# A change to a kernel

A Trainium2 kernel in raw Bass. Each change is traced through the code before it is run; then its result is given, and at the end why.

## The inputs

From the reference program:

~~~python
D_MODEL = 1024
BATCH = 1
SEQ = 256
DEPTH = 2
GRID_W = 64
CTX_LEN = 256
N_MIXERS = 2
EXPAND = 2
D_INNER = EXPAND * D_MODEL
HG_HEAD_DIM = 128
HG_HEADS = D_INNER // HG_HEAD_DIM
HG_CHUNK = 32
N_HG_LAYERS = (DEPTH + 1) // 2
MLA_NOPE_DIM = 128
MLA_ROPE_DIM = 64
MLA_V_DIM = 128
MLA_HEADS = D_INNER // MLA_V_DIM
MLA_Q_RANK = D_MODEL // 4
MLA_KV_RANK = D_MODEL // 8
MLA_SCALE = (MLA_NOPE_DIM + MLA_ROPE_DIM) ** -0.5
N_MLA_LAYERS = DEPTH // 2
ROPE_THETA = 10000.0
ROPE_AXIS_DIM = MLA_ROPE_DIM // 2
Q_BLOCK = 128
NORM_EPS = 1e-6
N_Q_HEADS = 8
N_KV_HEADS = 2
HEAD_DIM = 64
Q_PER_KV = N_Q_HEADS // N_KV_HEADS
ATTN_WIDTH = N_Q_HEADS * HEAD_DIM
KV_WIDTH = N_KV_HEADS * HEAD_DIM
WINDOW = 128
BLOCK = 128
ROPE_BASE = 10000.0
POOL_GROUPS = 4
POOL_GROUP_DIM = 64
POOL_WIDTH = POOL_GROUPS * POOL_GROUP_DIM
POOL_WINDOWS = (2, 4, 8, 16)
FOURIER_GROUPS = 4
FOURIER_GROUP_DIM = 64
FOURIER_WIDTH = FOURIER_GROUPS * FOURIER_GROUP_DIM
N_BRANCHES = 3
D_FF = 2816
def setup_inputs(seed=0):
    out = dict(first_inputs(seed))
    for name, value in second_inputs(seed + 1).items():
        if name != "x":
            out[name + "_2"] = value
    return out
def setup_inputs(seed=0):
    import zlib
    import numpy as np
    out = dict(_drawn_inputs(seed))
    spreads = {}
    factors = {'mla_qa_norm': 2.774,
     'ctx_2': 4.292,
     'norm_mix_2': 8.0,
     'norm_ffn_2': 8.0,
     'attn_sink_2': 8.0,
     'pool_scale_2': 8.0}
    for name, (base, spread) in spreads.items():
        noise = np.random.default_rng([zlib.crc32(name.encode()), seed]).standard_normal(out[name].shape)
        drawn = base * np.exp(spread * noise) if base else spread * noise
        out[name] = __import__('jax').numpy.asarray(drawn.astype(out[name].dtype))
    for name, factor in factors.items():
        out[name] = (out[name] * factor).astype(out[name].dtype)
    return out
~~~

## The kernel

This version passes the check below. Parts that the changes do not touch are left out, as marked.

~~~python
import concourse.bass as bass
from concourse import mybir
from contextlib import ExitStack, contextmanager
import numpy as np
D = 1024
KT = D // 128
CTX = 256
LAT = 256
T = CTX + LAT
NG = T // 128
EPS = 1e-6
HG_HEADS = 16
PAIRS = HG_HEADS // 2
# ... lines 14 to 16 left out
MLA_HEADS = 16
QB_W = 192
# ... lines 19 to 22 left out
D_FF = 2816
FT = D_FF // 128
# ... lines 25 to 31 left out
def raised(n):
    return n + 1
# ... lines 34 to 56 left out
class Ring:
# ... lines 58 to 78 left out
    def wait_loaded(self, eng, name, j, turn):
        s = self.stages[name]
        eng.wait_ge(self.loaded[j], s["loads"][j] + 16 * s["parts"][j] * (turn + 1))
    def fill(self, sp, name, copies):
        s = self.stages[name]
        def turn_of(t, first):
            for j in range(s["slots"]):
                need = s["need"][j] if first else s["first"] + s["slots"] * (t - 1) + j + 1
                if not first or need:
                    wait_apart(sp, self.used, need)
                for dst, src in copies(j, t):
                    sp.dma_start(dst, src).then_inc(self.loaded[j], 16)
# ... lines 91 to 94 left out
def build(nc, w, const, out):
    F32, I32 = mybir.dt.float32, mybir.dt.int32
    ALU, ACT, AX = mybir.AluOpType, mybir.ActivationFunctionType, mybir.AxisListType.X
    V, S, PE = nc.vector, nc.scalar, nc.tensor
    ctx = ExitStack()
    with ctx:
# ... lines 101 to 104 left out
        ps = ctx.enter_context(nc.psum_tensor("ps", [128, 8, 512], F32))[:, :, :]
# ... lines 106 to 108 left out
        xT = sb("xT", KT * T).rearrange("p (k t) -> p k t", k=KT)
        hT = sb("hT", KT * T).rearrange("p (k t) -> p k t", k=KT)
        ring_mem = sb("ring_mem", Ring.WORDS)
        ident = sb("ident", 128)
        ones = {n: sb(f"ones{n}", 128) for n in (1024, 256, 128)}
        VEC = 520
        vecs = sb("vecs", VEC)
        COND, PRE, POST, MIX, FFN, FINAL, OG, QAG, KVG, PSC, ADAB, MODB, CONV = (
            0, 32, 48, 64, 80, 96, 104, 105, 107, 108, 112, 160, 256)
        sil = sb("sil", 32)
# ... lines 119 to 135 left out
        x_in = at(4 * D).rearrange("p (g d) -> p g d", g=4)
        v_in = [at(128) for _ in range(6)]
        at = Place()
        oz = at(HG_HEADS * T).rearrange("p (h t) -> p h t", h=HG_HEADS)
# ... lines 140 to 156 left out
        ozm = at(MLA_HEADS * LAT).rearrange("p (h t) -> p h t", h=MLA_HEADS)
# ... lines 158 to 199 left out
        hid = at(FT * T).rearrange("p (f t) -> p f t", f=FT)
# ... lines 201 to 205 left out
        x_loaded, ctx2_loaded, vec_loaded, tab_loaded, msk_loaded = sem("x_loaded"), sem("ctx2_loaded"), sem("vec_loaded"), sem("tab_loaded"), sem("msk_loaded")
        dve_step, act_step, pool_step = sem("dve_step"), sem("act_step"), sem("pool_step")
        vec_turned, vec_ready, x_turned, x_copied = sem("vec_turned"), sem("vec_ready"), sem("x_turned"), sem("x_copied")
        rows_kept, mod_turned, coef_ready = sem("rows_kept"), sem("mod_turned"), sem("coef_ready")
        sig_c, sil_ready = sem("sig_c"), sem("sil_ready")
# ... lines 211 to 213 left out
        proj_full, act_freed, dve_freed, sig_ready = sem("proj_full"), sem("act_freed"), sem("dve_freed"), sem("sig_ready")
# ... lines 215 to 217 left out
        kt_full, kt_free, st_full, st_ready, o_full, o_squared, ms_full, rt_ready, o_ready = (
            sem("kt_full"), sem("kt_free"), sem("st_full"), sem("st_ready"), sem("o_full"), sem("o_squared"),
            sem("ms_full"), sem("rt_ready"), sem("o_ready"))
        y_kept, x_added = sem("y_kept"), sem("x_added")
# ... lines 222 to 229 left out
        mg_full, gates_ready, mg_read, y_ready, out_full = (
            sem("mg_full"), sem("gates_ready"), sem("mg_read"), sem("y_ready"), sem("out_full"))
        tap_ready, conv_ready, sf_ready, hid_ready = sem("tap_ready"), sem("conv_ready"), sem("sf_ready"), sem("hid_ready")
        o_turned, out_kept, out_stored = sem("o_turned"), sem("out_kept"), sem("out_stored")
        ring = Ring(ring_mem, loaded, strips_used)
# ... lines 235 to 240 left out
        ring.stage("mla_b", 2, 1280, PAIRS // 2, [5, 5])
        ring.stage("mla_out", 4, 2048, 2, [1] * 4)
        for l in range(2):
# ... lines 244 to 250 left out
            ring.stage(f"up{l}", 2, 2048, FT // 2, [2] * 2)
            ring.stage(f"down{l}", 4, FT * 128, 2, [1] * 4)
        NORMS = [("hg_pre", 8), ("hg_post", 8), ("mla_pre", 8), ("qa", 2), ("kva", 1), ("mla_post", 8),
# ... lines 254 to 256 left out
        HNORMS = [("hg_pre", 2), ("mla_pre", 2), ("mix0", 2), ("ffn0", 2), ("mix1", 2), ("ffn1", 1)]
        h_no = {name: n for n, (name, _) in enumerate(HNORMS)}
        h_base = {name: 8 * sum(p for _, p in HNORMS[:n]) for n, (name, _) in enumerate(HNORMS)}
        mod_turn = {"ada0": 0, "ada1": 2, "mod0": 4, "mod1": 8}
        h_end = {name: h_base[name] + 8 * p for name, p in HNORMS}
        def norm_scalar(act, name, src, sq, n, between=lambda: None):
            k_n = dict(NORMS)[name]
            for k in range(k_n):
                S.activation(sq(k), src(k), ACT.Square).then_inc(squared, 1)
            between()
            act.wait_ge(stat_summed, norm_no[name] + 1)
            if norm_no[name]:
                act.wait_ge(normed, sq_base[name])
            S.activation(root[:, 0:n], ps[:, STAT, 0:n], ACT.Sqrt, bias=eps).then_inc(root_ready, 1)
# ... lines 271 to 283 left out
        def normed_vector(name, src, c0, c1):
            for k in range(8):
                V.tensor_tensor(hT[:, k, c0:c1], src(k), rstd[:, 0:c1 - c0], ALU.mult).then_inc(normed, 1)
        def rows_scalar(act, name, first, end):
            def turn(t):
                for g in range(3):
                    wait_strip(act, name, 2 * g + 1, t)
                    S.activation(mod_rows[0:2, g % 2 * 512:g % 2 * 512 + 512], ps[0:2, 3 + g, :], ACT.Copy).then_inc(rows_kept, 1)
            if end - first == 1:
                turn(first)
            else:
                with act.Fori(first, end) as t:
                    turn(t)
        def modulate_scalar(act, name, shift, halves):
            act.wait_ge(coef_ready, h_no[name] + 1)
            for k in range(8):
                act.wait_ge(normed, sq_base[name] + k + 1)
                for c in halves:
                    cols = slice(c * 256, c * 256 + 256)
                    S.activation(hT[:, k, cols], hT[:, k, cols], ACT.Identity, scale=coef[:, k, c:c + 1],
# ... lines 304 to 306 left out
        rows = lambda ap: ap.rearrange("(k p) -> k p", p=128)
# ... lines 308 to 310 left out
        VSRC = [((0, 0, 8), rows(w["c_ctx"])), ((0, 8, 16), rows2(w["c"])), ((0, 16, 24), rows(w["c_ctx_2"])),
                ((0, 24, 32), rows2(w["c_2"])), ((0, 32, 48), rows2(w["norm_pre"])), ((0, 48, 64), rows2(w["norm_post"])),
                ((0, 64, 80), rows2(w["norm_mix_2"])), ((0, 80, 96), rows2(w["norm_ffn_2"])), ((0, 96, 104), rows(w["norm_final_2"])),
                ((0, 104, 105), w["hg_o_norm"]), ((0, 105, 107), rows2(w["mla_qa_norm"])), ((0, 107, 108), w["mla_kva_norm"]),
                ((0, 108, 112), rows2(w["pool_scale_2"])), ((1, 0, 48), rows2(w["ada_b"])), ((2, 0, 96), rows2(w["b_mod_2"]))]
        VSRC += [((3 + n, 0, 88), conv[88 * n:88 * n + 88, :]) for n in range(3)]
        N_VEC = len(VSRC) + 1
# ... lines 318 to 322 left out
        block = ctx.enter_context(nc.Block())
        wk = {n: w[n].rearrange("l (k p) n -> l p k n", p=128) for n in
              ("ada_w", "hg_w_in", "hg_w_out", "mla_w_in", "mla_w_qb", "mla_w_kvb", "mla_w_out", "w_mod_2", "w_in_2",
               "w_br_pool_2", "w_br_four_2", "w_out_2", "w_up_2", "w_down_2")}
        def strip(name, j, k):
            return ring.slot(name, j).rearrange("p (k n) -> p k n", k=k)
        HG_ORDER = (2, 3, 0, 4, 1)
        @block.sync
# ... lines 331 to 336 stand in the diff
            ring.fill(sp, "hg_out", lambda j, t: [(strip("hg_out", j, 16), wk["hg_w_out"][0][:, :, bass.ds(t * 512 + j * 128, 128)])])
            ring.fill(sp, "ada1", lambda j, t: [(strip("ada1", j, 8), wk["ada_w"][1][:, :, bass.ds(t * 1536 + j * 256, 256)])])
            mw = wk["mla_w_in"][0]
            ring.fill(sp, "mla_a", lambda j, t: [(strip("mla_a", 0, 8), mw[:, :, 0:256])] if j == 0 else
                      [(strip("mla_a", 1, 8)[:, :, 0:192], mw[:, :, 256:448]),
                       (strip("mla_a", 1, 8)[:, :, 192:256], mw[:, :, 384:448])])
            ring.fill(sp, "mla_z", lambda j, t: [(strip("mla_z", j, 8), mw[:, :, bass.ds(t * 1024 + j * 256 + 448, 256)])])
            def mla_b(j, t):
# ... lines 345 to 348 left out
                for k in range(2):
                    src = wk["mla_w_qb"][0][:, k, bass.ds(pair * (2 * QB_W), 2 * QB_W)].rearrange("p (h c) -> p h c", h=2)
                    out_ += [(nope[:, k], src[:, :, 0:128]), (rope[:, k], src[:, :, 128:192])]
                return out_ + [(ring.slot("mla_b", j)[:, 768:1280], wk["mla_w_kvb"][0][:, 0, bass.ds(pair * (2 * KVB_W), 2 * KVB_W)])]
            ring.fill(sp, "mla_b", mla_b)
            ring.fill(sp, "mla_out", lambda j, t: [(strip("mla_out", j, 16), wk["mla_w_out"][0][:, :, bass.ds(t * 512 + j * 128, 128)])])
            for l in range(2):
                if l == 0:
                    ring.fill(sp, "mod0", lambda j, t: [(strip("mod0", j, 8), wk["w_mod_2"][0][:, :, bass.ds(t * 1536 + j * 256, 256)])])
                def w_in(j, t):
                    s = strip(f"in{l}", j, 8)
# ... lines 360 to 364 left out
                ring.fill(sp, f"in{l}", w_in)
                if l == 0:
                    ring.fill(sp, "mod1", lambda j, t: [(strip("mod1", j, 8), wk["w_mod_2"][1][:, :, bass.ds(t * 1536 + j * 256, 256)])])
                def merge(j, t):
                    if j < 3:
                        return [(strip(f"merge{l}", j, 8), wk["w_in_2"][l][:, :, bass.ds(t * 256 + (1280 + j * 1024), 256)])]
                    s = strip(f"merge{l}", 3, 8)
# ... lines 372 to 375 left out
                ring.fill(sp, f"merge{l}", merge)
                ring.fill(sp, f"out{l}", lambda j, t: [(strip(f"out{l}", j, 8), wk["w_out_2"][l][:, :, j * 256:j * 256 + 256])])
                ring.fill(sp, f"up{l}", lambda j, t: [
                    (strip(f"up{l}", j, 8)[:, :, 0:128], wk["w_up_2"][l][:, :, bass.ds((t * 2 + j) * 128, 128)]),
                    (strip(f"up{l}", j, 8)[:, :, 128:256], wk["w_up_2"][l][:, :, bass.ds((t * 2 + j) * 128 + D_FF, 128)])])
                ring.fill(sp, f"down{l}", lambda j, t: [(strip(f"down{l}", j, FT), wk["w_down_2"][l][:, :, bass.ds(t * 512 + j * 128, 128)])])
            for g in range(4):
                sp.wait_ge(out_kept, g + 1)
            sp.dma_start(out[0].rearrange("(g p) d -> p g d", p=128), o_out).then_inc(out_stored, 16)
            sp.wait_ge(out_stored, 16)
# ... lines 386 to 392 left out
        def mods_tensor(pe, name, cond, first, end):
            def turned(g, t):
                pe.wait_ge(rows_kept, t * 3 + (mod_turn[name] * 3 + g + 1))
                for m in range(4):
                    col = t * 24 + (g * 8 + m * 2) if isinstance(t, int) else bass.ds(t * 24 + (g * 8 + m * 2), 2)
                    PE.matmul(ps[:, 6, col:col + 2] if isinstance(t, int) else ps[:, 6, col],
                              mod_rows[0:2, g % 2 * 512 + m * 128:g % 2 * 512 + m * 128 + 128], ident[0:2, 0:2],
                              start=True, stop=True).then_inc(mod_turned, 1)
            def turn(t):
                for j in range(6):
                    ring.wait_loaded(pe, name, j, t)
                    wj = strip(name, j, 8)
                    for k in range(8):
                        mm = PE.matmul(ps[0:2, 3 + j // 2, (j % 2) * 256:(j % 2) * 256 + 256], view(sil, (8, 2), at=cond + k), wj[:, k, :],
# ... lines 407 to 416 left out
        def hg_project_tensor(pe, i, idx):
# ... lines 418 to 422 left out
            if idx in (0, 1):
                if not first_turn:
                    pe.wait_ge(act_freed, i * 6 - 1 + idx)
            elif idx in (2, 3):
                pe.wait_ge(act_freed, i * 6 + idx - 1)
            elif idx in (4, 5):
                pe.wait_ge(act_freed, i * 6 + idx - 1)
# ... lines 430 to 433 left out
            if j < 4:
                for k in range(8):
                    if first_turn and idx == 0:
                        wait_h(pe, "hg_pre", k)
                    mm = PE.matmul(bank, wj[:, k, m * 128:m * 128 + 128], hT[:, k, :], start=k == 0, stop=k == 7)
# ... lines 439 to 442 left out
            else:
                for g in range(2):
                    tok = (2 * m + g) * 128
                    for k in range(8):
                        mm = PE.matmul(bank[:, g * 256:g * 256 + 256], hT[:, k, tok:tok + 128], wj[:, k, :],
# ... lines 448 to 457 left out
        LV = (3, 4)
        KTB = (2, 5)
        STB = (3, 4, 2)
# ... lines 461 to 463 left out
        def hg_scores_tensor(pe, i, term):
            if term == 0:
                pe.wait_ge(unpacked, i + 1)
                if not (isinstance(i, int) and i == 0):
                    pe.wait_ge(rt_ready, raised(i * 2))
# ... lines 469 to 480 left out
        def hg_turn_tensor(pe, i):
            pe.wait_ge(merged, i * LEVELS + LEVELS)
            for n in range(4):
# ... lines 484 to 486 left out
                for u in range(4):
                    c = d * PC + (half * 4 + u) * 128
                    mm = PE.transpose(ps[:, KTB[n % 2], u * 128:u * 128 + 128], Kw[:, c:c + 128], ident)
# ... lines 490 to 520 left out
        def hg_core_after(pe, i, idx):
            if idx == 0:
                hg_scores_tensor(pe, i, 0)
            if idx < 7:
                hg_scores_tensor(pe, i, idx + 1)
            if idx == 7:
                hg_turn_tensor(pe, i)
            if idx == 8:
                hg_states_tensor(pe, i)
# ... lines 530 to 543 stand in the diff
            with pe.Fori(1, ring.stages[name]["turns"]) as t:
                turn(t, True)
        def wait_strip(eng, name, j, t):
            s = ring.stages[name]
            eng.wait_ge(strips_used, t * s["slots"] + (s["first"] + j + 1))
        def mla_in_tensor(pe):
            ring.wait_loaded(pe, "mla_a", 0, 0)
            wj = strip("mla_a", 0, 8)
            for m in range(2):
                for k in range(8):
                    if m == 0:
                        wait_h(pe, "mla_pre", k)
                    mm = PE.matmul(ps[:, 0, m * 256:m * 256 + 256], wj[:, k, m * 128:m * 128 + 128], hT[:, k, CTX:T],
# ... lines 557 to 559 left out
            wj = strip("mla_a", 1, 8)
            for m in range(2):
                for k in range(8):
                    mm = PE.matmul(ps[:, 1 + m, :], wj[:, k, m * 128:m * 128 + 128], hT[:, k, :], start=k == 0, stop=k == 7)
            strip_used(mm)
            with pe.Fori(0, 2) as t:
                for j in range(4):
                    ring.wait_loaded(pe, "mla_z", j, t)
                    pe.wait_ge(z_kept, raised(t * 4 + j))
                    wj = strip("mla_z", j, 8)
                    for m in range(2):
                        for k in range(8):
                            mm = PE.matmul(ps[:, 3 + j % 2, m * 256:m * 256 + 256], wj[:, k, m * 128:m * 128 + 128],
                                           hT[:, k, CTX:T], start=k == 0, stop=k == 7)
# ... lines 574 to 579 left out
        def mla_pairs_tensor(pe):
            pe.wait_ge(qj_ready, 1)
            with pe.Fori(0, PAIRS // 2) as t:
                for j in range(2):
# ... lines 584 to 588 left out
                    pe.wait_ge(pt_kept, raised(p * 4))
# ... lines 590 to 599 left out
                    for g in range(NG):
# ... lines 601 to 614 left out
                    for c in range(4):
                        pe.wait_ge(p_ready, p * 4 + c + 1)
                        if c >= 2:
                            pe.wait_ge(pt_kept, raised(p * 4 + c - 1))
                        for g in range(NG):
                            mm = PE.transpose(ps[:, 4 + c % 2, g * 128:g * 128 + 128], Pm[:, c, g * 128:g * 128 + 128], ident)
                        mm.then_inc(pt_full, 1)
                    pe.wait_ge(pv_kept, raised(p))
                    for hd in range(2):
                        pe.wait_ge(pt_kept, raised(p * 4 + 2 * hd + 2))
                        for g in range(NG):
                            mm = PE.matmul(ps[:, 6, hd * 256:hd * 256 + 256], vm[:, g, hd * 128:hd * 128 + 128],
                                           PTm[:, hd, g, :], start=g == 0, stop=g == NG - 1)
# ... lines 628 to 631 left out
        def in_tensor(pe, l):
            b = base(l)
            c0 = CTX * l
            n, groups = T - c0, range(2 * l, NG)
# ... lines 636 to 674 left out
        def side_turned(pe, j, n):
            pe.wait_ge(rows_kept, j * 6 + (mod_turn["mod1"] * 3 + n + 1))
            for m in range(2):
                PE.matmul(ps[:, 0, n * 4 + m * 2:n * 4 + m * 2 + 2], mod_rows[0:2, n % 2 * 512 + m * 128:n % 2 * 512 + m * 128 + 128],
                          ident[0:2, 0:2], start=True, stop=True).then_inc(mod_turned, 1)
# ... lines 680 to 688 left out
        def attend_tensor(pe, l):
# ... lines 690 to 696 left out
            with pe.Fori(0, 4) as j:
# ... lines 698 to 710 left out
                for s in range(nc_ // 2):
# ... lines 712 to 716 left out
                    for c in (2 * s, 2 * s + 1):
# ... lines 718 to 720 left out
                        pe.wait_ge(pt_kept, raised(j * nc_ + (b["combo"] + c - 1)))
                        for kg in range(kgs):
                            mm = PE.transpose(ps[:, (6, 1)[c % 2], kg * 128:kg * 128 + 128],
                                              sc[:, c % 4, kg * 128:kg * 128 + 128], ident)
# ... lines 725 to 727 left out
                    if s == 0:
                        pe.wait_ge(pv_kept, raised(j + b["pvk"]))
                    pe.wait_ge(pt_kept, raised(j * nc_ + (b["combo"] + 2 * s + 2)))
# ... lines 731 to 739 left out
        def branches_tensor(pe, l):
            b = base(l)
            seqs = range(l, 2)
            pe.wait_ge(pv_kept, raised(b["pvk"] + 4))
# ... lines 744 to 773 left out
        def merge_tensor(pe, l):
# ... lines 775 to 778 left out
            with pe.Fori(0, 4) as t:
                for m in range(2):
                    for j in range(3):
                        if m == 0:
                            ring.wait_loaded(pe, name, j, t)
                        if j == 0:
                            pe.wait_ge(gates_ready, raised(t * 6 + (3 * m + 24 * l)))
                        wj = strip(name, j, 8)
                        for k in range(8):
                            mm = PE.matmul(ps[:, j, 0:n], wj[:, k, m * 128:m * 128 + 128], hT[:, k, c0:T], start=k == 0, stop=k == 7)
# ... lines 789 to 791 left out
                    pe.wait_ge(mg_read, raised(t * 2 + (m + 8 * l)))
                    wj = strip(name, 3, 8)
                    for j, (k0, k1) in enumerate(((0, 4), (4, 6), (6, 8))):
                        for k in range(k0, k1):
                            mm = PE.matmul(ps[:, 3 + j, 0:n], wj[:, k, m * 128:m * 128 + 128], brT[:, k, c0:T],
                                           start=k == k0, stop=k == k1 - 1)
                        if j < 2 or m == 0:
                            mm.then_inc(mg_full, 1)
                mm.then_inc(strips_used, 4)
        def wait_merge(eng, l, t, m, bank):
            if m == 1 and bank == 5:
                wait_strip(eng, f"merge{l}", 3, t)
            else:
# ... lines 805 to 816 stand in the diff
                        mm.then_inc(out_full, 1)
                strip_used(mm)
        def up_tensor(pe, l):
            n, c0 = T - CTX * l, CTX * l
            name = f"up{l}"
            def turn(t, reused):
                for j in range(2):
                    ring.wait_loaded(pe, name, j, t)
                    if reused:
                        pe.wait_ge(conv_ready, t * 2 + (j - 1 + FT * l))
                    wj = strip(name, j, 8)
                    for m in range(2):
                        for k in range(8):
                            if not reused and j == 0 and m == 0:
                                wait_h(pe, f"ffn{l}", k)
                            mm = PE.matmul(ps[:, 2 * j + m, 0:n], wj[:, k, m * 128:m * 128 + 128], hT[:, k, c0:T],
                                           start=k == 0, stop=k == 7)
                    strip_used(mm)
            turn(0, False)
            with pe.Fori(1, FT // 2) as t:
                turn(t, True)
        XB = dict(hg_out=0, mla_out=8, out0=16, down0=24, out1=32, down1=40)
# ... lines 839 to 844 stand in the diff
                bank, col = (6, at_) if n < 5 else (7, 0)
# ... lines 846 to 858 stand in the diff
            norm_tensor(pe, "hg_pre", lambda k: hT[:, k, :], ones[1024], T)
            mods_tensor(pe, "ada0", 0, 1, 2)
            for idx in range(10):
                hg_project_tensor(pe, 0, idx)
            with pe.Fori(1, PAIRS) as i:
# ... lines 864 to 873 stand in the diff
            norm_tensor(pe, "mla_pre", lambda k: hT[:, k, :], ones[1024], T)
            mods_tensor(pe, "ada1", 0, 1, 2)
            mla_in_tensor(pe)
            mla_pairs_tensor(pe)
            pe.wait_ge(pv_kept, raised(8))
            pe.wait_ge(ctx2_loaded, 16)
            for k in range(KT):
                for g in range(2):
                    mm = PE.transpose(ps[:, 4 + k // 2, (k % 2) * 256 + g * 128:(k % 2) * 256 + g * 128 + 128],
# ... lines 883 to 889 stand in the diff
                n, c0 = T - CTX * l, CTX * l
                if l == 0:
                    pe.wait_ge(mod_ready, 2)
                    mods_tensor(pe, "mod0", 16, 0, 1)
                norm_tensor(pe, f"mix{l}", lambda k: hT[:, k, :], ones[1024], T)
                if l == 0:
                    mods_tensor(pe, "mod0", 16, 1, 4)
                in_tensor(pe, l)
                attend_tensor(pe, l)
                branches_tensor(pe, l)
                merge_tensor(pe, l)
# ... lines 901 to 908 stand in the diff
                for g in range(2):
                    mm = PE.transpose(ps[:, k // 2, (k % 2) * 256 + g * 128:(k % 2) * 256 + g * 128 + 128],
                                      hT[:, k, g * 128:g * 128 + 128], ident)
                if k % 2:
                    mm.then_inc(o_turned, 1)
        def hg_project_scalar(act, i, idx):
            wait_projected(act, i, idx)
            bank = ps[:, idx % 2, :]
            m = idx % 2
            first_turn = isinstance(i, int) and i == 0
            if idx < 4:
# ... lines 920 to 923 left out
                S.activation(f_st[:, d, m * T:m * T + T], bank, ACT.Sigmoid)
                S.activation(k_st[:, d, m * T:m * T + T], bank, ACT.Sigmoid, scale=-1.0).then_inc(act_freed, 1)
            elif idx < 8:
                if idx >= 6:
                    act.wait_ge(dve_freed, i * 4 + idx - 5)
                elif idx == 4 and not first_turn:
                    act.wait_ge(o_ready, raised(i * 2 - 2))
                S.activation(sg[:, m, :], bank, ACT.Sigmoid).then_inc(sig_ready, 1)
            else:
                S.activation(v_st[:, 2 * m:2 * m + 2, :], bank, ACT.Copy).then_inc(act_freed, 1)
        def hg_keys_scalar(act, i, term):
# ... lines 935 to 939 left out
            S.activation(view(K_c, (2 * h, PC // (2 * h)), (h, 2), (1, h)), comb(Kw, h), ACT.Copy).then_inc(kc_ready, 1)
        def hg_turn_scalar(act, i):
            for n in range(4):
                act.wait_ge(kt_full, i * 4 + n + 1)
                d, half = divmod(n, 2)
                S.activation(kTw[:, d, half * 4:half * 4 + 4, :], ps[:, KTB[n % 2], :], ACT.Copy).then_inc(kt_free, 1)
        def hg_mean_scalar(act, i):
            for hd in range(2):
                act.wait_ge(o_full, raised(i * 2 + hd + 1))
                S.activation(o_sq[:, hd, :], ps[:, OB[hd], :], ACT.Square).then_inc(o_squared, 1)
            for hd in range(2):
                act.wait_ge(ms_full, i * 2 + hd + 1)
                S.activation(hg_root[hd], ps[:, MSB[hd], :], ACT.Sqrt, bias=eps).then_inc(rt_ready, 1)
        hg_root = (root, rstd)
        def y_scalar(act, name, n, base_):
            with act.Fori(0, 2) as t:
                for j in range(4):
                    wait_strip(act, name, j, t)
                    S.activation(view(hT, (1, n), at=t * (4 * T) + j * T), ps[:, j, 0:n], ACT.Copy).then_inc(y_kept, 1)
        def mla_scalar(act):
            with act.Fori(0, 2) as t:
                for j in range(4):
                    wait_strip(act, "mla_z", j, t)
                    act.wait_ge(z_kept, raised(t * 4 + j))
                    S.activation(sgm[:, j % 2, :], ps[:, 3 + j % 2, :], ACT.Sigmoid).then_inc(z_signed, 1)
            act.wait_ge(in_dve_kept, 2)
            norm_scalar(act, "qa", lambda k: qa[:, k, :], lambda k: sqm[:, k * LAT:k * LAT + LAT], LAT)
            norm_scalar(act, "kva", lambda k: kva, lambda k: sqm[:, 2 * LAT:2 * LAT + T], T)
            with act.Fori(0, PAIRS // 2) as t:
                for j in range(2):
                    p = t * 2 + j
                    act.wait_ge(mp_full, p * 5 + 1)
                    S.activation(qn.rearrange("p h t -> p (h t)"), ps[:, 4, :], ACT.Copy).then_inc(mp_act_kept, 1)
                    for hd in range(2):
                        act.wait_ge(mp_full, p * 5 + 3 + hd)
                        S.activation(kn[:, hd, :], ps[:, hd, :], ACT.Copy).then_inc(mp_act_kept, 1)
                    for c in range(4):
                        act.wait_ge(s_max, p * 4 + c + 1)
                        S.activation(Pm[:, c, :], ps[:, c, :], ACT.Exp, scale=MLA_SCALE, bias=stm[:, c, 1:2],
                                     accum_out=stm[:, c, 2:3]).then_inc(s_exp, 1)
                    for c in range(4):
                        hd, qg = divmod(c, 2)
                        act.wait_ge(pt_full, p * 4 + c + 1)
                        S.activation(PTm[:, hd, :, qg * 128:qg * 128 + 128],
                                     ps[:, 4 + c % 2, :].rearrange("p (g q) -> p g q", g=NG), ACT.Copy).then_inc(pt_kept, 1)
        def in_scalar(act, l):
# ... lines 986 to 988 left out
            S.activation(kb, ps[:, 0, :], ACT.Copy).then_inc(in_act_kept, 1)
            for j in range(4):
# ... lines 991 to 994 left out
                S.activation(q_raw[:, j, 0:T - c0], ps[:, 2 + j, 0:T - c0], ACT.Copy).then_inc(in_act_kept, 1)
        def attend_scalar(act, l):
            b = base(l)
            groups = range(2 * l, NG)
            nc_ = 2 * len(groups)
            combos = [(h2, g) for h2 in range(2) for g in groups]
            with act.Fori(0, 4) as j:
                def exp(c):
# ... lines 1003 to 1005 left out
                    S.activation(sc[:, c % 4, 0:nk], sc[:, c % 4, 0:nk], ACT.Exp, bias=stb[:, c % 4, 1:2],
                                 accum_out=stb[:, c % 4, 2:3])
                    S.activation(stb[:, c % 4, 3:4], sink[:, bass.ds(j + (l * 8 + h2 * 4), 1)], ACT.Exp,
                                 bias=stb[:, c % 4, 1:2]).then_inc(s_exp, 1)
                def keep(c):
# ... lines 1011 to 1015 left out
                    S.activation(PTb[:, 0:kgs, (g % 2) * 128:(g % 2) * 128 + 128],
                                 ps[:, (6, 1)[c % 2], 0:kgs * 128].rearrange("p (g q) -> p g q", g=kgs), ACT.Copy).then_inc(pt_kept, 1)
                def side(n):
                    wait_strip(act, "mod1", n, j)
                    S.activation(mod_rows[0:2, n % 2 * 512:n % 2 * 512 + 256], ps[0:2, 0, 256:512], ACT.Copy).then_inc(rows_kept, 1)
# ... lines 1021 to 1033 left out
                S.activation(view(brT, (1, T - CTX * l), at=j * T + CTX * l), ps[:, 7, CTX * l:T], ACT.Copy).then_inc(pv_kept, 1)
        def branches_scalar(act, l):
            b = base(l)
            ns = 2 - l
            for gp in range(2):
                act.wait_ge(br_full, b["br"] + 2 + 2 * ns + gp + 1)
                S.activation(brT[:, 4 + gp, l * 256:T], ps[:, gp, l * 256:T], ACT.Identity,
                             scale=vecs[:, PSC + 2 * l + gp:PSC + 2 * l + gp + 1]).then_inc(br_act_kept, 1)
            for ct in range(2):
                act.wait_ge(br_full, b["br"] + 4 + 2 * ns + ns * (ct + 1))
                S.activation(brT[:, 6 + ct, l * 256:T], ps[:, 6 + ct, l * 256:T], ACT.Copy).then_inc(br_act_kept, 1)
        def merge_scalar(act, l):
            n = T - CTX * l
            with act.Fori(0, 4) as t:
                for m in range(2):
                    act.wait_ge(mg_read, raised(t * 2 + (m + 8 * l)))
                    for j in range(3):
                        wait_merge(act, l, t, m, j)
                        S.activation(gts[:, j, 0:n], ps[:, j, 0:n], ACT.Sigmoid).then_inc(gates_ready, 1)
        def up_scalar(act, l):
            n = T - CTX * l
            def tap(k, f, part):
                return vecs[:, bass.ds(f + (CONV + (l * 3 + k) * 44 + part * FT), 1)]
            with act.Fori(0, FT // 2) as t:
                for j in range(2):
                    f = t * 2 + j
                    wait_strip(act, f"up{l}", j, t)
                    if j == 0:
                        act.wait_ge(hid_ready, raised(f + FT * l))
                    for part in range(2):
                        S.activation(acc[:, 2 * j + part, 0:n], ps[:, 2 * j + part, 0:n], ACT.Identity,
                                     scale=tap(1, f, part)).then_inc(tap_ready, 1)
                for j in range(2):
                    f = t * 2 + j
                    act.wait_ge(conv_ready, f + (FT * l + 1))
# ... lines 1069 to 1083 stand in the diff
            for idx in range(10):
                hg_project_scalar(act, 0, idx)
            with act.Fori(1, PAIRS) as i:
                for idx in range(10):
                    if idx < LEVELS:
                        hg_keys_scalar(act, i - 1, idx + 1)
                    hg_project_scalar(act, i, idx)
                    if idx == 7:
                        hg_turn_scalar(act, i - 1)
                hg_mean_scalar(act, i - 1)
            for term in range(1, LEVELS + 1):
                hg_keys_scalar(act, PAIRS - 1, term)
            hg_turn_scalar(act, PAIRS - 1)
            hg_mean_scalar(act, PAIRS - 1)
            y_scalar(act, "hg_out", T, 0)
            act.wait_ge(y_kept, 8)
            norm_scalar(act, "hg_post", lambda k: hT[:, k, :], lambda k: oz[:, k, :], T)
            rows_scalar(act, "ada1", 0, 1)
            act.wait_ge(x_added, 8)
            norm_scalar(act, "mla_pre", xcol, lambda k: hT[:, k, :], T)
            rows_scalar(act, "ada1", 1, 2)
            modulate_scalar(act, "mla_pre", mod_a[1], (0, 1))
            mla_scalar(act)
            y_scalar(act, "mla_out", LAT, 8)
            act.wait_ge(y_kept, 16)
            norm_scalar(act, "mla_post", lambda k: hT[:, k, 0:LAT], lambda k: ozm[:, k, :], LAT)
            for l in range(2):
                n, c0 = T - CTX * l, CTX * l
                if l == 0:
                    rows_scalar(act, "mod0", 0, 1)
                act.wait_ge(x_added, 16 + 16 * l)
                act.wait_ge(x_copied, KT + 4)
                norm_scalar(act, f"mix{l}", xcol, lambda k: hT[:, k, :], T)
                if l == 0:
                    rows_scalar(act, "mod0", 1, 4)
# ... lines 1119 to 1123 left out
                act.wait_ge(x_added, 24 + 16 * l)
                norm_scalar(act, f"ffn{l}", lambda k: xT[:, k, c0:T], lambda k: hT[:, k, 0:n], n)
                modulate_scalar(act, f"ffn{l}", mod_b[l][:, 24:32, :], range(l, 2))
                up_scalar(act, l)
            act.wait_ge(x_added, 48)
            norm_scalar(act, "final", lambda k: xT[:, k, CTX:T], lambda k: hT[:, k, 0:LAT], LAT)
            for k in range(8):
                act.wait_ge(normed, sq_base["final"] + k + 1)
                S.activation(hT[:, k, 0:LAT], hT[:, k, 0:LAT], ACT.Identity, scale=vecs[:, FINAL + k:FINAL + k + 1]).then_inc(h_ready, 1)
        def hg_unpack_vector(dve, st, i):
            first = isinstance(i, int) and i == 0
            if not first:
                dve.wait_ge(o_full, raised(i * 2))
            dve.wait_ge(act_freed, i * 6 + 4)
# ... lines 1138 to 1144 left out
        def hg_scores_vector(dve, st, i, term):
            src = [ps[:, LV[b], :].rearrange("p (u t) -> p u t", u=4) for b in range(2)]
            dst = [A_w[:, 4 * b:4 * b + 4, :] for b in range(2)]
            if term == 0:
                for b in range(2):
                    dve.wait_ge(lv_full, i * 16 + b + 1)
                    V.tensor_copy(dst[b], src[b]).then_inc(lv_free, 1)
# ... lines 1152 to 1160 left out
            for b in range(2):
                mask = view(masks_i, (0, 4), (1, 128), at=(term - 1) * 128)
                V.copy_predicated(dst[b], mask, src[b]).then_inc(lv_free, 1)
# ... lines 1164 to 1166 left out
        def hg_states_vector(dve, st, i):
            for s in range(3):
                dve.wait_ge(st_full, i * 3 + s + 1)
                for hd in range(2):
                    for d in range(2):
                        src = ps[:, STB[s], (hd * 2 + d) * 128:(hd * 2 + d) * 128 + 128]
# ... lines 1173 to 1182 left out
        def hg_gate_vector(dve, i, idx):
# ... lines 1184 to 1191 left out
            else:
                V.tensor_tensor(view(oz, (1, T), at=(i * 2 + m) * T), bank, sg[:, m, :], ALU.mult).then_inc(dve_freed, 1)
        def hg_read_vector(dve, st, i):
            for hd in range(2):
                dve.wait_ge(rt_ready, raised(i * 2 + hd + 1))
# ... lines 1197 to 1199 left out
                V.scalar_tensor_tensor(zs, o_tmp[:, hd, :], vecs[:, OG:OG + 1], hg_root[hd], ALU.mult, ALU.mult).then_inc(o_ready, 1)
        def post_vector(dve, st, name, gate, gain, c0, n):
            st.link(V.tensor_tensor(coef, gate, view(gain, (1, 8), (0, 2)), ALU.mult))
            norm_vector(dve, st, name, n)
            for k in range(8):
                V.tensor_tensor(hT[:, k, 0:n], hT[:, k, 0:n], rstd[:, 0:n], ALU.mult).then_inc(normed, 1)
            for k in range(8):
# ... lines 1207 to 1212 left out
                ins.then_inc(x_added, 1)
# ... lines 1214 to 1222 left out
        def mla_vector(dve, st):
# ... lines 1224 to 1238 left out
            V.scalar_tensor_tensor(kva, kva, vecs[:, KVG:KVG + 1], rstd, ALU.mult, ALU.mult).then_inc(normed, 1)
# ... lines 1240 to 1278 left out
        def attend_vector(dve, st, l):
# ... lines 1280 to 1284 left out
            with st.loop(0, 4, 1 + 4 * nc_) as j:
# ... lines 1286 to 1321 left out
                if l == 0:
                    dve.wait_ge(mod_turned, j * 12 + (mod_turn["mod1"] * 12 + 12))
                    V.tensor_tensor(view(mod_b[1], (2, 12), (1, 2), at=j * 24), ps[:, 0, 0:24].rearrange("p (m c) -> p m c", c=2),
                                    view(vecs, (1, 12), (0, 2), at=j * 12 + MODB + 48), ALU.add).then_inc(mod_ready, 1)
# ... lines 1326 to 1336 left out
        def merge_vector(dve, st, l):
            n, c0 = T - CTX * l, CTX * l
            with st.loop(0, 4, 2) as t:
                for m in range(2):
                    M = t * 2 + m
                    dve.wait_ge(y_ready, raised(M + 8 * l))
                    for j in range(3):
                        dve.wait_ge(gates_ready, raised(M * 3 + (24 * l + j + 1)))
# ... lines 1345 to 1347 left out
                    dve.wait_ge(mg_read, raised(M + (8 * l + 1)))
                    st.link(V.tensor_tensor(brg[:, 0, 0:n], brg[:, 0, 0:n], brg[:, 1, 0:n], ALU.add))
                    V.tensor_tensor(view(yT, (1, n), at=M * T + c0), brg[:, 0, 0:n], brg[:, 2, 0:n], ALU.add).then_inc(y_ready, 1)
        def add_gated(k, bank, gate, l):
            for c in range(l, 2):
                cols = view(xT, (1, 256), at=k * T + c * 256)
                ins = V.scalar_tensor_tensor(cols, ps[:, bank, (c - l) * 256:(c - l) * 256 + 256],
                                             gate(k, c), cols, ALU.mult, ALU.add)
            ins.then_inc(x_added, 1)
# ... lines 1357 to 1365 left out
        def up_vector(dve, st, l):
            n, ns = T - CTX * l, 2 - l
            def tap(k, f, part):
                return vecs[:, bass.ds(f + (CONV + (l * 3 + k) * 44 + part * FT), 1)]
            with st.loop(0, FT // 2, 4) as t:
                for j in range(2):
                    f = t * 2 + j
                    dve.wait_ge(tap_ready, f * 2 + (2 * FT * l + 2))
                    for k, (d0, s0) in ((0, (1, 0)), (2, (0, 1))):
                        for part in range(2):
                            a = 2 * j + part
                            dst = view(acc, (256, ns), (1, 255), at=a * T + d0)
                            src = ps[:, a, 0:n].rearrange("p (s t) -> p s t", s=ns)[:, :, s0:s0 + 255]
                            ins = V.scalar_tensor_tensor(dst, src, tap(k, f, part), dst, ALU.mult, ALU.add)
                        if k == 0:
                            st.link(ins)
                        else:
                            ins.then_inc(conv_ready, 1)
                for j in range(2):
                    f = t * 2 + j
                    dve.wait_ge(sf_ready, f + (FT * l + 1))
                    st.link(V.tensor_tensor(acc[:, 2 * j, 0:n], acc[:, 2 * j, 0:n], acc[:, 2 * j + 1, 0:n], ALU.mult))
                    V.tensor_tensor(view(hid, (1, n), at=f * T), acc[:, 2 * j, 0:n], sgf[:, j, 0:n], ALU.mult).then_inc(hid_ready, 1)
        def down_vector(dve, l):
            with dve.Fori(0, 2) as t:
                for j in range(4):
                    wait_strip(dve, f"down{l}", j, t)
                    add_gated(t * 4 + j, j, lambda k, c: view(mod_b[l], (1, 1), at=(k + 40) * 2 + c), l)
        @block.vector
        def _(dve):
            st = Steps(dve, dve_step)
            V.memset(ones[1024], 1.0 / 1024)
            V.memset(ones[256], 1.0 / 256)
            V.memset(ones[128], 1.0 / 128)
# ... lines 1400 to 1405 stand in the diff
            V.tensor_copy(vecs[:, 0:432], ps[:, 6, 0:432])
# ... lines 1407 to 1415 stand in the diff
            mod_vector(dve, "ada0", 2, mod_a[0], ADAB)
            dve.wait_ge(mod_ready, 1)
            modulate_coef(st, mod_a[0][:, 8:16, :], vecs[:, PRE:PRE + 8])
            for idx in range(4, 8):
                hg_gate_vector(dve, 0, idx)
            hg_unpack_vector(dve, st, 0)
            def core(i, gates):
                hg_scores_vector(dve, st, i, 0)
# ... lines 1424 to 1431 left out
            with st.loop(1, PAIRS, LEVELS + 4) as i:
                core(i - 1, True)
            core(PAIRS - 1, False)
            dve.wait_ge(h_ready, h_end["hg_pre"])
            post_vector(dve, st, "hg_post", mod_a[0][:, 16:24, :], vecs[:, POST:POST + 8], 0, T)
            norm_vector(dve, st, "mla_pre", T)
            normed_vector("mla_pre", xcol, 0, T)
            mod_vector(dve, "ada1", 2, mod_a[1], ADAB + 24)
            dve.wait_ge(mod_ready, 2)
            dve.wait_ge(x_added, 8)
            modulate_coef(st, mod_a[1][:, 8:16, :], vecs[:, PRE + 8:PRE + 16])
            mla_vector(dve, st)
            for n in range(4):
                dve.wait_ge(x_turned, KT + n + 1)
                V.tensor_copy(xT[:, 2 * n:2 * n + 2, 0:CTX], ps[:, 4 + n, :].rearrange("p (k t) -> p k t", k=2)).then_inc(x_copied, 1)
            dve.wait_ge(h_ready, h_end["mla_pre"])
            post_vector(dve, st, "mla_post", mod_a[1][:, 16:24, :], vecs[:, POST + 8:POST + 16], CTX, LAT)
            for l in range(2):
                n, c0 = T - CTX * l, CTX * l
                def mix_coef():
                    dve.wait_ge(x_added, 16 + 16 * l)
                    modulate_coef(st, mod_b[l][:, 8:16, :], vecs[:, MIX + 8 * l:MIX + 8 * l + 8])
# ... lines 1454 to 1457 left out
                normed_vector(f"mix{l}", xcol, 0, T)
# ... lines 1459 to 1468 left out
                modulate_coef(st, mod_b[l][:, 32:40, :], vecs[:, FFN + 8 * l:FFN + 8 * l + 8])
                norm_vector(dve, st, f"ffn{l}", n)
                normed_vector(f"ffn{l}", lambda k: xT[:, k, c0:T], c0, T)
# ... lines 1472 to 1474 left out
            normed_vector("final", lambda k: xT[:, k, CTX:T], 0, LAT)
# ... lines 1476 to 1479 left out
        def move_pool(pool, i):
            if not (isinstance(i, int) and i == 0):
                pool.wait_ge(o_full, raised(i * 2))
                pool.wait_ge(st_ready, i)
            wait_apart(pool, act_freed, i * 6 + 6)
# ... lines 1485 to 1487 left out
        def _(pool):
            pool.dma_start(ident, const["ident"]).then_inc(tab_loaded, 16)
            pool.dma_start(masks_i, const["masks"]).then_inc(msk_loaded, 16)
            move_pool(pool, 0)
            with pool.Fori(1, PAIRS) as i:
                move_pool(pool, i)
            pool.wait_ge(o_ready, raised(2 * PAIRS))
# ... lines 1495 to 1574 left out
~~~

## The check

Each version is built for the chip and then run in the instruction-level simulator with its race detector on. The run must end, and the outputs must be finite and agree with the reference within bounds. A version can fail by a data race, a semaphore race, a deadlock, NaN or inf, wrong values, a read of memory that it has not written, or a refusal by the build. The simulator fills memory that was never written with NaN and refuses most reads of bytes that still belong to an earlier tile.

## Change 1, to the kernel above

~~~diff
--- before.py
+++ after.py
@@ -331,6 +331,9 @@
         def _(sp):
             sp.dma_start(x_in[:, 0:2, :], w["ctx"][0].rearrange("(g p) d -> p g d", p=128)).then_inc(x_loaded, 16)
             sp.dma_start(x_in[:, 2:4, :], w["x"][0].rearrange("(g p) d -> p g d", p=128)).then_inc(x_loaded, 16)
+            for rows, src in VSRC[1::2]:
+                tile_, r0, r1 = rows
+                sp.dma_start(v_in[tile_][r0:r1, :], src).then_inc(vec_loaded, 16)
             ring.fill(sp, "ada0", lambda j, t: [(strip("ada0", j, 8), wk["ada_w"][0][:, :, bass.ds(t * 1536 + j * 256, 256)])])
             ring.fill(sp, "hg_in", lambda j, t: [(strip("hg_in", j, 8),
                       wk["hg_w_in"][0][:, :, bass.ds(t * 256 + HG_ORDER[j] * 2048, 256)])])
@@ -530,14 +533,18 @@
             if idx == 9:
                 hg_out_tensor(pe, i)
                 hg_mean_tensor(pe, i)
-        def outer_tensor(pe, name, src, n, kts, freed, freed_base):
+        def outer_tensor(pe, name, src, n, kts, freed, freed_base, ready, done=()):
             def turn(t, reused):
                 for j in range(4):
-                    ring.wait_loaded(pe, name, j, t)
+                    if reused or j >= len(done):
+                        ring.wait_loaded(pe, name, j, t)
                     if reused:
                         pe.wait_ge(freed, (t - 1) * 4 + (freed_base + j + 1))
                     wj = strip(name, j, kts)
-                    for k in range(kts):
+                    k0 = 0 if reused or j >= len(done) else done[j]
+                    for k in range(k0, kts):
+                        if not reused and j == 0:
+                            ready(k)
                         mm = PE.matmul(ps[:, j, 0:n], wj[:, k, :], src(k), start=k == 0, stop=k == kts - 1)
                     strip_used(mm)
             turn(0, False)
@@ -805,12 +812,14 @@
                 eng.wait_ge(mg_full, t * 11 + (44 * l + 6 * m + bank + 1))
         def out_tensor(pe, l):
             n, c0 = T - CTX * l, CTX * l
-            pe.wait_ge(y_ready, raised(8 * l + 8))
+            pe.wait_ge(gates_ready, raised(24 * l + 24))
             for j in range(4):
                 ring.wait_loaded(pe, f"out{l}", j, 0)
                 wj = strip(f"out{l}", j, 8)
                 for m in range(2):
                     for k in range(8):
+                        if j == 0 and m == 0:
+                            pe.wait_ge(y_ready, raised(8 * l + k + 1))
                         mm = PE.matmul(ps[:, 2 * j + m, 0:n], wj[:, k, m * 128:m * 128 + 128], yT[:, k, c0:T],
                                        start=k == 0, stop=k == 7)
                     if m == 0:
@@ -839,6 +848,13 @@
         @block.tensor
         def _(pe):
             pe.wait_ge(tab_loaded, 16)
+            pe.wait_ge(x_loaded, 32)
+            for k in range(KT):
+                if k >= 4:
+                    pe.wait_ge(x_copied, k - 3)
+                for g in range(NG):
+                    mm = PE.transpose(ps[:, k % 4, g * 128:g * 128 + 128], x_in[:, g, k * 128:k * 128 + 128], ident)
+                mm.then_inc(x_turned, 1)
             pe.wait_ge(vec_loaded, 16 * N_VEC)
             at_ = 0
             for n, rows in enumerate(VROWS):
@@ -846,13 +862,6 @@
                 mm = PE.transpose(ps[:, bank, col:col + rows], v_in[n][0:rows, :], ident[0:rows, 0:rows])
                 at_ += rows
             mm.then_inc(vec_turned, 1)
-            pe.wait_ge(x_loaded, 32)
-            for k in range(KT):
-                if k >= 4:
-                    pe.wait_ge(x_copied, k - 3)
-                for g in range(NG):
-                    mm = PE.transpose(ps[:, k % 4, g * 128:g * 128 + 128], x_in[:, g, k * 128:k * 128 + 128], ident)
-                mm.then_inc(x_turned, 1)
             pe.wait_ge(sil_ready, 1)
             pe.wait_ge(x_copied, KT)
             mods_tensor(pe, "ada0", 0, 0, 1)
@@ -864,10 +873,21 @@
                 for idx in range(10):
                     hg_project_tensor(pe, i, idx)
                     hg_core_after(pe, i - 1, idx)
+            pe.wait_ge(act_freed, PAIRS * 6)
+            EARLY = HG_HEADS - 2
+            early = [(j, k) for j in range(2) for k in range(EARLY)]
             for idx in range(10):
                 hg_core_after(pe, PAIRS - 1, idx)
-            pe.wait_ge(o_ready, raised(2 * PAIRS))
-            outer_tensor(pe, "hg_out", lambda k: oz[:, k, :], T, 16, y_kept, 0)
+                for j, k in early[4 * idx:4 * idx + 4]:
+                    if k == 0:
+                        ring.wait_loaded(pe, "hg_out", j, 0)
+                    if j == 0 and k == 0:
+                        pe.wait_ge(o_ready, raised(EARLY))
+                    PE.matmul(ps[:, j, :], strip("hg_out", j, 16)[:, k, :], oz[:, k, :], start=k == 0, stop=False)
+            def o_heads(k):
+                if k >= EARLY:
+                    pe.wait_ge(o_ready, raised(k + 1))
+            outer_tensor(pe, "hg_out", lambda k: oz[:, k, :], T, 16, y_kept, 0, o_heads, (EARLY, EARLY))
             norm_tensor(pe, "hg_post", lambda k: oz[:, k, :], ones[1024], T)
             pe.wait_ge(mod_ready, 1)
             mods_tensor(pe, "ada1", 0, 0, 1)
@@ -883,7 +903,7 @@
                                       ctx2_in[:, g, k * 128:k * 128 + 128], ident)
                 if k % 2:
                     mm.then_inc(x_turned, 1)
-            outer_tensor(pe, "mla_out", lambda k: ozm[:, k, :], LAT, 16, y_kept, 8)
+            outer_tensor(pe, "mla_out", lambda k: ozm[:, k, :], LAT, 16, y_kept, 8, lambda k: None)
             pe.wait_ge(x_copied, KT + 4)
             norm_tensor(pe, "mla_post", lambda k: ozm[:, k, :], ones[1024], LAT)
             for l in range(2):
@@ -901,8 +921,9 @@
                 out_tensor(pe, l)
                 norm_tensor(pe, f"ffn{l}", lambda k: hT[:, k, 0:n], ones[1024], n)
                 up_tensor(pe, l)
-                pe.wait_ge(hid_ready, raised(FT * (l + 1)))
-                outer_tensor(pe, f"down{l}", lambda k: hid[:, k, 0:n], n, FT, x_added, XB[f"down{l}"])
+                pe.wait_ge(conv_ready, FT * (l + 1))
+                outer_tensor(pe, f"down{l}", lambda k: hid[:, k, 0:n], n, FT, x_added, XB[f"down{l}"],
+                             lambda k: pe.wait_ge(hid_ready, raised(FT * l + k + 1)))
             norm_tensor(pe, "final", lambda k: hT[:, k, 0:LAT], ones[1024], LAT)
             pe.wait_ge(h_ready, FINAL_READY)
             for k in range(KT):
@@ -1069,15 +1090,17 @@
                     S.activation(sgf[:, j, 0:n], acc[:, 2 * j + 1, 0:n], ACT.Sigmoid).then_inc(sf_ready, 1)
         @block.scalar
         def _(act):
-            for rows, src in VSRC:
+            for rows, src in VSRC[0::2]:
                 tile_, r0, r1 = rows
                 act.dma_start(v_in[tile_][r0:r1, :], src).then_inc(vec_loaded, 16)
             act.dma_start(sink, bass.AP(w["attn_sink_2"].tensor, 0, [[0, 128], [1, 16]])).then_inc(vec_loaded, 16)
-            act.wait_ge(vec_ready, 1)
-            S.activation(sil, vecs[:, 0:32], ACT.Sigmoid).then_inc(sig_c, 1)
+            def conditions():
+                act.wait_ge(vec_ready, 1)
+                S.activation(sil, vecs[:, 0:32], ACT.Sigmoid).then_inc(sig_c, 1)
+                rows_scalar(act, "ada0", 0, 1)
             xcol = lambda k: xT[:, k, :]
             act.wait_ge(x_copied, KT)
-            norm_scalar(act, "hg_pre", xcol, lambda k: hT[:, k, :], T, lambda: rows_scalar(act, "ada0", 0, 1))
+            norm_scalar(act, "hg_pre", xcol, lambda k: hT[:, k, :], T, conditions)
             rows_scalar(act, "ada0", 1, 2)
             modulate_scalar(act, "hg_pre", mod_a[0], (0, 1))
             act.wait_ge(vec_loaded, 16 * N_VEC)
@@ -1400,6 +1423,9 @@
             V.memset(eps, EPS)
             for n, raised_sem in enumerate((rt_ready, o_ready, z_kept, pt_kept, pv_kept, gates_ready, mg_read, y_ready, hid_ready, o_full)):
                 V.memset(raise_at[:, n:n + 1], 0.0).then_inc(raised_sem, 1)
+            for k in range(KT):
+                dve.wait_ge(x_turned, k + 1)
+                V.tensor_copy(xT[:, k, :], ps[:, k % 4, :]).then_inc(x_copied, 1)
             dve.wait_ge(msk_loaded, 16)
             dve.wait_ge(vec_loaded, 16 * N_VEC)
             dve.wait_ge(vec_turned, 1)
@@ -1407,9 +1433,6 @@
             V.tensor_copy(vecs[:, 432:520], ps[:, 7, 0:88]).then_inc(vec_ready, 1)
             dve.wait_ge(sig_c, 1)
             V.tensor_tensor(sil, sil, vecs[:, 0:32], ALU.mult).then_inc(sil_ready, 1)
-            for k in range(KT):
-                dve.wait_ge(x_turned, k + 1)
-                V.tensor_copy(xT[:, k, :], ps[:, k % 4, :]).then_inc(x_copied, 1)
             xcol = lambda k: xT[:, k, :]
             norm_vector(dve, st, "hg_pre", T)
             normed_vector("hg_pre", xcol, 0, T)
~~~

### Trace

1. The hunks in order.
   - SP: also issues the `VSRC[1::2]` loads into `v_in`, on `vec_loaded`.
   - `outer_tensor`: gains `ready` and `done`, skips finished k steps in turn 0, and waits per k at j=0. It uses banks 0-3.
   - `out_tensor`: `gates_ready` at the top, and `y_ready` per k at j=0, m=0.
   - PE start: the x transposes (banks 0-3) move ahead of the vec transposes (banks 6, 7).
   - PE after the pair loop: 28 early `hg_out` matmuls into banks 0 and 1, between the core steps of pair 7.
   - `mla_out`: a null `ready`.
   - `down`: `conv_ready` first, then `hid_ready` per k.
   - ACT: issues `VSRC[0::2]`; the sigmoid of the conditions moves into `between`.
   - DVE: the x copies move ahead of the vec copies.

2. Split vec loads. `VSRC` has 15+3 = 18 entries; the odd and even slices take 9 each, and with `sink` that makes 19 = `N_VEC`. Every printed wait on `vec_loaded` is for `16 * N_VEC` = 304, the sum of all loads, so no partial count can be met by the wrong DMA. The loop variable `rows` becomes local to the SP function, and no printed line there calls the helper `rows`. Destinations are disjoint row ranges of `v_in`.

3. Start-up order.
   - PE waits `tab_loaded` 16 and `x_loaded` 32, then transposes k=0..3 into banks 0..3. k=4 waits `x_copied` 1, and k=7 waits 4.
   - DVE does its memsets, then copies k when `x_turned` reaches k+1. Neither side needs anything from the vec path, so no cycle.
   - PE then waits `vec_loaded` and transposes into banks 6 and 7. DVE at that time reads at most banks 0-3.
   - The DVE vec copies wait `vec_turned`. `mods_tensor` writes banks 3-5 and 6 only after `sil_ready` and `x_copied` KT, which cover the reads of bank 3 and bank 6.

4. Could moving the sigmoid make a loop? ACT waits `x_copied` 8, issues eight Squares into `hT`, then `conditions` waits `vec_ready`. That comes from DVE after `vec_turned`, which PE raises with nothing from ACT but the `vec_loaded` loads that ACT issues before its first wait. The sigmoid raises `sig_c`, DVE raises `sil_ready`, PE starts the `ada0` matmuls, and `rows_scalar` then waits for their strips. PE reaches `norm_tensor` after `mods_tensor`, while `stat_summed` is awaited by ACT only after `between()`. The chain runs forward.
   `eps` and `vecs` are not read by the Squares. `eps` is read after `stat_summed`, downstream of `x_copied`, which DVE raises after the memsets.

5. Are banks 0 and 1 free for the early matmuls? Per pair `act_freed` rises at idx 0-3, 8 and 9, so 6; eight pairs give 48 = `PAIRS * 6`. The last projections in banks 0 and 1 are idx 8 and 9, read by ACT's `v_st` copies, which are increments 47 and 48. DVE's gates on idx 4-7 read earlier contents of those banks.

6. Does the core of pair 7 write banks 0 or 1 meanwhile? The printed lists are `LV=(3,4)`, `KTB=(2,5)`, `STB=(3,4,2)`. `OB` and `MSB` are left out. In the loop, the core of pair i-1 runs between projections of pair i that use banks 0 and 1, and the `rt_ready` wait guarding the mean's banks stands in `hg_scores_tensor` term 0, after project idx 0 has already written bank 0. That placement fits `OB` and `MSB` being outside 0 and 1. Every bank is its own zero region, so a `start=True` elsewhere does not clear the bits of banks 0 and 1, as the Trainium skill's PSUM page states.

7. Early list by hand. 2×14 = 28 items, four per idx:
   - idx 0: j=0, k=0..3, after `wait_loaded` j=0 and `o_ready` raised(14) = 15.
   - idx 3: items 12..15, that is j=0, k=12, 13 and j=1, k=0, 1, with `wait_loaded` j=1.
   - idx 6: items 24..27, the last. Nothing is lost to idx 7-9.

   `o_ready` starts at 1 and rises twice per pair, so 15 means pairs 0-6, heads 0-13, exactly those read. The increment sits on the `scalar_tensor_tensor` that `hg_read_vector` issues per head.

8. Can that wait deadlock? It needs `hg_read_vector(6)`. The lines of `core` are left out, but `core(PAIRS - 1, False)` is followed directly by `post_vector`, so each core holds its own read, and DVE's core 6 precedes core 7. That read needs `rt_ready` from ACT's `hg_mean_scalar(6)`, fed by PE's idx 9 of the last loop trip, already issued. The `hg_out` loads follow `hg_in` in SP's order, and all `hg_in` strips are used by then.

9. `outer_tensor` for `hg_out`.
   - Turn 0, j=0: load wait skipped (done earlier), k0=14; `ready(14)` waits 16, `ready(15)` waits 17; start=False for both, so they add to the open sum.
   - j=1: k=14, 15, after 17 is met.
   - j=2, 3: load wait, k=0..15 into banks 2 and 3. These came after `o_ready` 17 before, and still do.
   - Turn 1: `reused` is true, so full k with all waits.

   Strip increments stay one per j. DVE's writes to heads 14 and 15 are disjoint from the early reads.

10. `out_tensor`. `gates_ready` rises 24 per layer; raised(24l+24) means ACT has read banks 0-2 for every M. Bank 0 alone is written during j=0, m=0. Are banks 3-5 still being read by DVE for M=7? They are first written at j=1, m=1, which PE reaches after k=7 of the first group waited `y_ready` raised(8l+8). The last `y_ready` follows DVE's wait on `mg_read` for M=7. `yT` row k is written at M=k, count 8l+k+1: l=1, k=3 waits raised(12) = 13, and that is row 3.

11. `down`. `conv_ready` is not in the raised list and rises once per f, 22 per layer; the wait is 22 or 44. It covers DVE's outer taps, and through `tap_ready` ACT's centre tap, so banks 0-3 are free. The later sigmoid and products read `acc` and `sgf`, not PSUM. `hid` row k needs raised(FT*l+k+1): l=1, k=21 waits 45 = 1+44. The lambda captures `l`, but it is called inside the same loop trip. j=1..3 follow on the same queue.

12. `mla_out`: nothing else changes, since `pv_kept` raised(8) still stands ahead of it.

13. No fault found. The riskiest new access is the early accumulation in banks 0 and 1 during pair 7's core. `pe.wait_ge(act_freed, PAIRS * 6)` and `pe.wait_ge(o_ready, raised(EARLY))` close it, with the residue in the unprinted `OB` and `MSB`. The forecast is a pass.

Verdict before the run: it passes the check (chance of passing: 88 in 100).

### Result

The version passed the check.

## Why change 1 passed

A near version failed with a data race:

~~~text
PsumBankConflict: PSUM bank conflict (core 0): PE WRITE(ps) and the earlier Activation READ(ps) both use PSUM bank 0, partitions 0-31, and nothing orders them: the earlier instruction is Activation instruction #632 and engine PE is only synchronized with Activation instructions through #631.
Prior Instruction I-5259 : ACT Activation wait:S[mg_full]>=R[Activation_tmp_5256] out=[dt.float32@arena_set+23584:[[29100, 128], [1, 512]]] in=[dt.float32@ps_set:[[4096, 128], [1, 512]], 0, 1, 0] func=ActivationFunctionType.Sigmoid  update:S[gates_ready]++1
[cut]
~~~

From that version to this one:

~~~diff
--- before.py
+++ after.py
@@ -813,4 +813,5 @@
         def out_tensor(pe, l):
             n, c0 = T - CTX * l, CTX * l
+            pe.wait_ge(gates_ready, raised(24 * l + 24))
             for j in range(4):
                 ring.wait_loaded(pe, f"out{l}", j, 0)
@@ -921,4 +922,5 @@
                 norm_tensor(pe, f"ffn{l}", lambda k: hT[:, k, 0:n], ones[1024], n)
                 up_tensor(pe, l)
+                pe.wait_ge(conv_ready, FT * (l + 1))
                 outer_tensor(pe, f"down{l}", lambda k: hid[:, k, 0:n], n, FT, x_added, XB[f"down{l}"],
                              lambda k: pe.wait_ge(hid_ready, raised(FT * l + k + 1)))
~~~

The weak place is that `out_tensor` reuses bank 0 after the merge. Before the change, `y_ready` raised(8l+8) stood at its top. It held PE until all eight merge steps were finished, and so until their gates had been read. The change waits for `y_ready` row by row, and its first wait, raised(8l+1), says only that step M=0 is done. `merge_tensor` itself last waits `gates_ready` raised(21) at layer 0, which covers M=0 to 6 (7×3).

When PE first writes bank 0, the M=7 sigmoid that reads it is therefore unguarded; banks 1 and 2 are first written after the wait raised(8l+8). The near version's message shows this: an ACT Sigmoid that waits on `mg_full`, updates `gates_ready` and reads bank 0 over 512 columns (so layer 0) races a PE write. PE is synchronized only through the instruction before it, #631. The PE instruction is not printed in the cut message; it is likely the first matmul of `out_tensor`.

`pe.wait_ge(gates_ready, raised(24 * l + 24))` closes it, since 8×3 gates are read per layer. The rule comes from the message: PE may not write a bank, in the same 32 partitions, that another engine's unordered read uses. The PSUM page of the Trainium skill also makes such an overlap a collision.

The second added wait, on `conv_ready`, protects bank 0 in `down` in the same way; banks 1-3 are first written after j=0 has waited `hid_ready` for every row. `up_tensor` last waits conv_ready 20 at layer 0, leaving f=20 and 21 uncovered, and f=20 is the last reader of bank 0. The near version lacks this wait too, but the message shown does not report that race.

The trace in hindsight. Step 10 decided it: it ties raised(24l+24) to the reads of banks 0-2 for every M. Step 11 does the same for `down`. Step 13 names a different access, the early accumulation, as riskiest; the near version broke at the access of step 10.

Step 8 says `core(PAIRS - 1, False)` "is followed directly by `post_vector`"; `dve.wait_ge(h_ready, h_end["hg_pre"])` stands between them.

Steps 6 and 8 rested on left-out lines (`OB`, `MSB`, the body of `core`), and step 10 on the unprinted increment of `mg_read` and the unprinted reads of banks 3-5. The pass shows that the simulator found no conflict there; it settles nothing about the chip.

To carry over. When one full-count wait is split into per-row waits, list every PSUM bank that the old wait freed through other engines, and check that a remaining wait, ahead of the first new write of each bank, covers its last reader.
